# A change to a kernel

A Trainium2 kernel in Tile. Each change is traced through the code before it is run; then its result is given, and at the end why.

## The inputs

From the reference program:

~~~python
D_MODEL = 1024
BATCH = 1
SEQ = 512
DEPTH = 2
DEC_BATCH = 8
DEC_SEQ = 1
PAST_LEN = 2048
PAGE_SIZE = 128
EPS = 1e-6
D_A = D_MODEL
CONV_A_W = 3
D_SSM = 2 * D_MODEL
SSM_HEADDIM = 64
H_SSM = D_SSM // SSM_HEADDIM
G_SSM = 8
N_SSM = 128
SSM_CONV_W = 4
SSM_CONV_DIM = D_SSM + 2 * G_SSM * N_SSM
SSD_CHUNK = 128
H_ATT = 16
KV_ATT = 4
HD_ATT = 64
ROT_DIM = HD_ATT // 4
ROPE_THETA = 500000.0
WINDOW = 128
MEM_LEN = 256
X_H = 4
X_HD = D_MODEL // X_H
D_FF = 2816
FFN_CONV_W = 3
N_BRANCH = 3
IN_SIZES = (D_A, D_A, D_A, D_SSM, SSM_CONV_DIM, H_SSM, H_ATT * HD_ATT, KV_ATT * HD_ATT, KV_ATT * HD_ATT, N_BRANCH * D_MODEL)
IN_DIM = sum(IN_SIZES)
kernel_name = 'hybrid_gated_parallel_decoder_step'
~~~

The reference program's inputs, by name, type and shape:

~~~text
x_prompt: float32 [1, 512, 1024]
x_sample: float32 [8, 1, 1024]
mem_prompt: float32 [1, 256, 1024]
state_conv_a: float32 [2, 8, 2, 1024]
state_ssm_conv: float32 [2, 8, 3, 4096]
state_ssm: float32 [2, 8, 32, 64, 128]
cache_swa_k: float32 [2, 8, 128, 4, 64]
cache_swa_v: float32 [2, 8, 128, 4, 64]
cache_mem_k: float32 [2, 8, 256, 4, 256]
cache_mem_v: float32 [2, 8, 256, 4, 256]
state_ffn_conv: float32 [2, 8, 2, 2816]
norm_mix_pre: float32 [2, 1024]
norm_mix_post: float32 [2, 1024]
w_in: float32 [2, 1024, 13856]
conv_a_w: float32 [2, 3, 1024]
w_a_out: float32 [2, 1024, 1024]
ssm_conv_w: float32 [2, 4, 4096]
ssm_conv_b: float32 [2, 4096]
ssm_dt_bias: float32 [2, 32]
ssm_a_log: float32 [2, 32]
ssm_d: float32 [2, 32]
ssm_norm: float32 [2, 2048]
w_ssm_out: float32 [2, 2048, 1024]
attn_sinks: float32 [2, 16]
w_attn_out: float32 [2, 1024, 1024]
w_out: float32 [2, 1024, 1024]
norm_x_pre: float32 [2, 1024]
norm_x_post: float32 [2, 1024]
norm_mem: float32 [2, 1024]
w_xq: float32 [2, 1024, 1024]
w_xk: float32 [2, 1024, 1024]
w_xv: float32 [2, 1024, 1024]
w_xo: float32 [2, 1024, 1024]
norm_ffn_pre: float32 [2, 1024]
norm_ffn_post: float32 [2, 1024]
w_ffn_in: float32 [2, 1024, 5632]
ffn_conv_w: float32 [2, 3, 2816]
ffn_conv_b: float32 [2, 2816]
w_ffn_out: float32 [2, 2816, 1024]
~~~

## The kernel

This version passes the check below. Parts that the changes do not touch are left out, as marked.

~~~python
from contextlib import ExitStack
import numpy as np
import concourse.bass as bass
import concourse.bacc as bacc
import concourse.tile as tile
from concourse import bass_utils, mybir
F32 = mybir.dt.float32
F32R = mybir.dt.float32r
I32 = mybir.dt.int32
AF = mybir.ActivationFunctionType
ALU = mybir.AluOpType
AX = mybir.AxisListType
P = 128
D = 1024
SEQ = 512
NB = 8
DEPTH = 2
HALF = 260
# ... lines 19 to 39 left out
C_ID, C_U, C_ST, C_ONE, C_MASK, C_COS, C_SIN, C_SELB, C_SELR = 0, 128, 256, 384, 512, 768, 1288, 1808, 1936
NCST = 1940
SHMASK = [i + 8 if i < 8 else (i - 8 if i < 16 else i) for i in range(32)]
def weave(*streams):
    live = [[g, n, 0] for g, n in streams]
    while live:
        s = min(live, key=lambda v: (v[2] + 0.5) / v[1])
        try:
            next(s[0])
            s[2] += 1
        except StopIteration:
            live.remove(s)
def build(tc, I, O):
    nc = tc.nc
    cnt = [0]
    def nm(s):
        cnt[0] += 1
        return f"{s}_{cnt[0]}"
    with ExitStack() as es:
        cpool = es.enter_context(tc.tile_pool(name="cst", bufs=1))
        wpool = es.enter_context(tc.tile_pool(name="w", bufs=4))
        ckpool = es.enter_context(tc.tile_pool(name="ck", bufs=NCK))
        ldpool = es.enter_context(tc.tile_pool(name="ld", bufs=NLD))
        sm = es.enter_context(tc.tile_pool(name="sm", bufs=2))
        dpool = es.enter_context(tc.tile_pool(name="dr", bufs=3, space=bass.MemoryType.DRAM))
        psd = es.enter_context(tc.tile_pool(name="psd", bufs=2, space=bass.MemoryType.PSUM))
        pss = es.enter_context(tc.tile_pool(name="pss", bufs=4, space=bass.MemoryType.PSUM))
        def C(s, shape=(P, 2, HALF), dt=F32):
            return ckpool.tile(list(shape), dt, tag="ck", name=nm(s))
        def S(s, shape, bufs=2, dt=F32):
            return sm.tile(list(shape), dt, tag=s, name=nm(s), bufs=bufs)
        def M(s, shape, dt=F32):
            return sm.tile(list(shape), dt, tag="m1", name=nm(s), bufs=NM1)
        def LD(s, shape, dt=F32):
            return ldpool.tile(list(shape), dt, tag="ld", name=nm(s))
        def PD():
            return psd.tile([P, 2, 512], F32, tag="pd", name=nm("pd"))
        def PS(shape=(P, 512)):
            return pss.tile(list(shape), F32, tag="ps", name=nm("ps"))
        V = nc.vector
        A = nc.scalar
        G = nc.gpsimd
        PE = nc.tensor
        def act(out, in_, f, **kw):
            return A.activation(out, in_, f, **kw)
        def tt(out, a, b, op):
            return V.tensor_tensor(out=out, in0=a, in1=b, op=op)
        def stt(out, a, s, b, op0, op1):
            return V.scalar_tensor_tensor(out=out, in0=a, scalar=s, in1=b, op0=op0, op1=op1)
        def AV(t, hf=None):
            return t[:, :, :HALF] if hf is None else t[:, hf, :HALF]
        def PV(t, hf=None):
            if len(t.shape) == 2:
                return t[:, 0:256]
            return t[:, :, 0:256] if hf is None else t[:, hf, 0:256]
        def SV(t, hf=None):
            if len(t.shape) == 2:
                return t[:, 256:260]
            return t[:, :, 256:260] if hf is None else t[:, hf, 256:260]
        def QV(t, hf=None, off=0):
            if hf is None:
                return t[:, off:off + 512].rearrange("p (a b) -> p a b", a=2)
            return t[:, off + 256 * hf:off + 256 * hf + 256]
        def S8(t, hf=None):
            if hf is None:
# ... lines 105 to 111 stand in the diff
        ones = cst[:, C_ONE:C_ONE + P]
        mask = cst[:, C_MASK:C_MASK + 2 * P]
        cosT = cst[:, C_COS:C_COS + 520].rearrange("p (a b) -> p a b", a=2)
        sinT = cst[:, C_SIN:C_SIN + 520].rearrange("p (a b) -> p a b", a=2)
        selb = cst[0:8, C_SELB:C_SELB + P]
        selr = cst[:, C_SELR:C_SELR + 4]
        mhalf = cpool.tile([P, 6], F32, name="mhalf")
        V.memset(mhalf, -0.5)
        memg = cpool.tile([P, DEPTH, 8], F32, name="memg")
        nc.sync.dma_start(out=memg, in_=I["memg"])
        def load_w(ap, nk):
            raw = wpool.tile([P, 8, P], F32, tag="wr", name=nm("wr"), bufs=3)
            nc.sync.dma_start(out=raw[:, :nk], in_=ap)
            h = wpool.tile([P, 8, P], F32R, tag="wh", name=nm("wh"))
            l = wpool.tile([P, 8, P], F32R, tag="wl", name=nm("wl"))
            A.copy(h[:, :nk], raw[:, :nk])
            tt(l[:, :nk], raw[:, :nk], h[:, :nk].bitcast(F32), ALU.subtract)
            return h, l, nk
        def load_wg(ap, nk, gain):
            raw = wpool.tile([P, 8, P], F32, tag="wr", name=nm("wr"), bufs=3)
            nc.sync.dma_start(out=raw[:, :nk], in_=ap)
            w = wpool.tile([P, 8, P], F32, tag="wh", name=nm("wg"))
            for k in range(nk):
                act(w[:, k], raw[:, k], AF.Identity, scale=gain(k))
            return w
        def load_tile(ap, kt):
            return [load_w(ap[:, k0:min(kt, k0 + 8)], min(kt, k0 + 8) - k0) for k0 in range(0, kt, 8)]
        def mm3(w, xs, outs, first, last):
            h, l, nk = w
            for k in range(nk):
                xh, xl = xs[k]
                for i, (a, b) in enumerate(((h, xh), (h, xl), (l, xh))):
                    for ps, hf in outs:
                        PE.matmul(ps, a[:, k], b[:, hf], start=(first and k == 0 and i == 0),
                                  stop=(last and k == nk - 1 and i == 2))
        def dense(ap, xs):
            kt = len(xs)
            ps = PD()
            outs = [(ps[:, hf, :HALF], hf) for hf in range(2)]
            for k0 in range(0, kt, 8):
                k1 = min(kt, k0 + 8)
                mm3(load_w(ap[:, k0:k1], k1 - k0), xs[k0:k1], outs, k0 == 0, k1 == kt)
            return ps
        def window(aps, xs):
            kt = len(xs)
            ws = [load_tile(ap, kt) for ap in aps]
            for hf in range(2):
                for i, w in enumerate(ws):
                    ps = PS()
                    k = 0
                    for blk in w:
                        mm3(blk, xs[k:k + blk[2]], [(ps[:, :HALF], hf)], k == 0, k + blk[2] == kt)
                        k += blk[2]
                    yield i, ps, hf
        def split(x, s, scale=None):
            h = C(s + "h", dt=F32R)
            l = C(s + "l", dt=F32R)
            split_to(h, l, x, scale)
            return h, l
        def split_to(h, l, x, scale=None):
            if scale is None:
                A.copy(h, x)
                tt(l, x, h.bitcast(F32), ALU.subtract)
            else:
                act(h, x, AF.Copy if isinstance(scale, float) else AF.Identity, scale=scale)
                stt(l, x, scale, h.bitcast(F32), ALU.mult, ALU.subtract)
        def newton(ps, n, scale):
            ms = S("nms", (P, n), 4)
            y = S("ny", (P, n), 4)
            V.tensor_scalar(ms, ps, scale, EPS, ALU.mult, ALU.add)
            G.tensor_tensor(out=y, in0=ms, in1=mhalf[:, 0:n], op=ALU.pow)
            return y
# ... lines 184 to 192 stand in the diff
                                  start=True, stop=True)
# ... lines 194 to 204 stand in the diff
                self.n = {}
            def add(self, x, hf=None):
                if self.acc is None:
                    self.acc = C("acc")
                for h in ((None,) if hf is None else (hf,)):
                    first = not self.n.get(h if h is not None else 0)
                    if first:
                        act(AV(self.acc, h), x, AF.Square)
                    else:
                        sq = C("sq")
                        act(AV(sq, h), x, AF.Square)
                        tt(AV(self.acc, h), AV(self.acc, h), AV(sq, h), ALU.add)
                for h in ((0, 1) if hf is None else (hf,)):
                    self.n[h] = True
        def post(w, xs_, gain, src, keep, nwin, nxt=None, final=False):
            sums = Sum()
            mg = [None] * 8
            def evac(m, ps, hf):
                if mg[m] is None:
                    mg[m] = C("mg")
                v = ps[:, :HALF] if hf is not None else AV(ps)
                act(AV(mg[m], hf), v, AF.Identity, scale=gain(m))
                sums.add(v, hf)
# ... lines 228 to 231 left out
            for hf in range(2):
                for m in range(8):
                    xo[m][hf] = M("xo", (P, HALF))
# ... lines 235 to 237 left out
            sp = [(C("sph", dt=F32R), C("spl", dt=F32R)) for _ in range(8)] if nxt else None
            sq2 = Sum()
            rm, rm2 = {}, {}
            def stat(hf):
                rm[hf] = Rms(sums.acc, D, hf)
            def bulk(hf):
                for m in range(8):
                    x = AV(mg[m], hf)
                    E = G if final and m % 4 == 3 else V
                    E.tensor_tensor(out=x, in0=x, in1=AV(r, hf), op=ALU.mult)
# ... lines 248 to 250 left out
            def store():
                for m in range(8):
                    G.dma_start(out=keep[:, m], in_=mg[m])
            def squares(hf):
                for m in range(8):
                    sq2.add(AV(mg[m], hf), hf)
            def late():
                rm[1].spread(r)
# ... lines 259 to 261 left out
                rm2[0] = Rms(sq2.acc, D, 0)
# ... lines 263 to 266 left out
                rm2[1] = Rms(sq2.acc, D, 1)
                for m in range(8):
                    split_to(sp[m][0], sp[m][1], mg[m], nxt(m))
# ... lines 270 to 274 left out
            for n, (i, ps, hf) in enumerate(window([w[m] for m in range(8 - nwin, 8)], xs_)):
# ... lines 276 to 278 left out
                if n == nwin + 1:
                    rm[0].spread(r)
            if nwin == 1:
                yield
                rm[0].spread(r)
# ... lines 284 to 288 left out
            rm[1].spread(r)
# ... lines 290 to 293 left out
        def after_norm(aps, x, gain, late, evac):
            n = len(aps)
            ws = [load_wg(ap, 8, gain) for ap in aps]
            pd = None
            wait = []
            for j in range(2 * n):
                hf, i = divmod(j, n)
                if j < 4:
                    ps = PS()
                else:
                    pd = pd or PD()
                    ps = pd[:, j % 2]
                for k in range(8):
                    PE.matmul(ps[:, :HALF], ws[i][:, k], x[k][:, hf], start=(k == 0), stop=(k == 7))
                wait.append((i, ps, hf))
                next(late)
                while j >= n and wait and wait[0][2] == 0:
                    evac(*wait.pop(0))
            for v in wait:
                evac(*v)
        def drain(gen):
            while True:
                try:
                    next(gen)
                except StopIteration as e:
                    return e.value
        def load_x(src, k):
# ... lines 321 to 372 stand in the diff
                    for i in range(2):
                        k = 2 * kq + i
                        hv = h[:, 4 * i:4 * i + 4].rearrange("p a b -> p (a b)")
                        lv = l[:, 4 * i:4 * i + 4].rearrange("p a b -> p (a b)")
                        for mb in range(2):
                            for n, (a, b) in enumerate(((ms[k][0], hv), (ms[k][1], hv), (ms[k][0], lv))):
                                PE.matmul(ps[:, mb], a[:, mb * P:(mb + 1) * P], b, start=(k == 0 and n == 0),
                                          stop=(k == 7 and n == 2))
                    yield
                for mb in range(2):
                    t = C("vm", (P, 512))
# ... lines 384 to 396 stand in the diff
        for L in range(DEPTH):
            prm = cpool.tile([P, NPRM], F32, tag="prm", name=f"prm{L}")
            nc.sync.dma_start(out=prm, in_=I["prm"][L])
            def pc(name, i=0, n=1):
                o = PO[name] + i
                return prm[:, o:o + n]
            hw = cpool.tile([P, 160], F32, tag="hw", name=f"hw{L}")
            V.tensor_scalar(hw, prm[:, PO["ssmw"]:PO["ssmw"] + 160], 0.5, None, ALU.mult)
            hf_ = cpool.tile([P, 88], F32, tag="hf", name=f"hf{L}")
# ... lines 406 to 411 left out
                return hw[:, k * 32 + j:k * 32 + j + 1]
            def sb(j):
                return hw[:, 128 + j:129 + j]
            xin = []
            def mixer_input():
                sums = Sum()
                for k in range(8):
                    sums.add(x[k])
                    if k % 2:
                        yield
                r = C("r")
                rm = Rms(sums.acc, D, None)
                yield
                rm.spread(r)
                yield
                for k in range(8):
# ... lines 428 to 434 stand in the diff
            dd = C("dd", (64, 2, HALF))
            act(dd, ps[:64, :, :HALF], AF.Identity, bias=prm[:64, PO["dtb"]:PO["dtb"] + 1])
            na = C("na", (64, 2, HALF))
            stt(na, dd, -1.0, dd, ALU.mult, ALU.min)
            e = C("e", (64, 2, HALF))
            act(e, na, AF.Exp)
            V.tensor_scalar(na, e, 1.0, None, ALU.add)
# ... lines 442 to 446 left out
            def rope(t, scale, s):
                ps = win(t)
                qa = C(s + "a")
                act(qa, AV(ps), AF.Copy, scale=scale)
# ... lines 451 to 460 left out
            for p in range(2):
                G.dma_start(out=O["p_swa_k"][L, p], in_=kr[p][0][:, 384:512])
            tps = PS((P, 4, 64))
            for c in range(4):
                PE.transpose(tps[:, c], dd[:, c // 2, (c % 2) * P:(c % 2 + 1) * P], ident[:64, :64])
# ... lines 466 to 470 left out
            ps1 = PS((P, 4, P))
            PE.matmul(ps1[:, 0], Um, daf, start=True, stop=True)
            PE.matmul(ps1[:, 1], Sm_, daf, start=True, stop=True)
            PE.matmul(ps1[:, 2], ones, daf, start=True, stop=True)
# ... lines 475 to 480 left out
            ps1 = PS((32, 512))
# ... lines 482 to 485 left out
            csd = dpool.tile([32, 512], F32, tag="csd", name=nm("csd"))
            G.dma_start(out=csd, in_=csT)
# ... lines 488 to 490 left out
            ps1 = PS((8, 64))
            PE.transpose(ps1, dds.rearrange("p a b -> p (a b)"), ident[:64, :64])
            ddt = M("ddt", (8, 64))
            V.tensor_copy(ddt, ps1)
            ps1 = PS((P, 2, 8, 4))
            PE.matmul(ps1.rearrange("p a b c -> p (a b c)"), selb, ddt, start=True, stop=True)
            dsel = M("dsel", (P, 16, 4))
            tt(dsel, ps1.rearrange("p a b c -> p (a b) c"), selr.unsqueeze(1).to_broadcast([P, 16, 4]), ALU.mult)
            dsm = S("dsm", (P, 16), 1)
            V.tensor_reduce(dsm, dsel, AX.X, ALU.add)
            vtok = [C("vtok", (P, 2, 2, P)) for _ in range(2)]
            vss = M("vss", (8, 256))
            for p in range(2):
                ps = win(T_VV + p)
                vf = C("vf")
                A.copy(vf, AV(ps))
                G.dma_start(out=O["p_swa_v"][L, p], in_=vf[:, 1, P:2 * P])
                tp = PS((P, 4, P))
                for c in range(4):
                    PE.transpose(tp[:, c], vf[:, c // 2, (c % 2) * P:(c % 2 + 1) * P], ident)
# ... lines 511 to 578 left out
            def prompt_attention():
                def scores(p, i):
                    k0 = 0 if i == 0 else (i - 1) * P
                    nk = P if i == 0 else 2 * P
# ... lines 583 to 601 left out
                def soft(p, i, st):
                    k0, nk, mx, sE = st
# ... lines 604 to 609 left out
                    sums = S("sums", (P, 2, 2, 2))
# ... lines 611 to 623 left out
                def transp(p, i, st):
                    k0, nk, mx, sE = st
                    PT = {}
# ... lines 627 to 638 left out
                def values(p, i, st, PT):
                    k0, nk, mx, sE = st
                    nkb = nk // P
                    op = PS((P, 4, P))
                    for kb in range(nkb):
                        blk = (k0 // P) + kb
                        for ei in range(2):
                            PE.matmul(op[ei * 64:(ei + 1) * 64].rearrange("p a b -> p (a b)"),
                                      vtok[blk // 2][:, blk % 2, p, ei * 64:(ei + 1) * 64],
                                      PT[ei, kb].rearrange("p a b -> p (a b)"), start=(kb == 0), stop=(kb == nkb - 1))
                    for rr in range(4):
                        A.copy(oc[p * 4 + rr][:, i // 2, (i % 2) * P:(i % 2 + 1) * P], op[:, rr])
# ... lines 651 to 754 left out
            def ssm_dense(g):
                if g < 8:
                    stx = M("stx", (P, 4, 4, 8))
                    G.dma_start(out=stx[:, :, 0:3], in_=I["st_ssm"][L, :, 4 * g:4 * g + 4])
                    pst = M("pst", (P, 4, 3))
                    Bc = conv_tile(T_B + g, g, 2, stx, pst)
                    yield
                    Cc = conv_tile(T_C + g, g, 3, stx, pst)
                    yield
                    xs = []
                    for i in range(2):
                        xs.append(conv_tile(T_XS + 2 * g + i, g, i, stx, pst))
                        yield
                    G.dma_start(out=O["p_ssm_conv"][L, :, 4 * g:4 * g + 4], in_=pst)
                    G.dma_start(out=O["s_ssm_conv"][L, :, 4 * g:4 * g + 4], in_=stx[:, :, 1:4])
                    conv[g] = (stx, Bc, Cc, xs)
                if g > 0:
                    zs = []
                    zs_s = M("zs_s", (P, 2, 8))
                    for i in range(2):
                        ps = win(T_Z + 2 * (g - 1) + i)
                        th = C("zt")
                        act(th, AV(ps), AF.Tanh, scale=0.5)
                        stt(th, th, 1.0, AV(ps), ALU.add, ALU.mult)
                        A.copy(S8(zs_s[:, i]), SV(th))
                        zs.append(th)
                        yield
                    zsil[g - 1] = (zs, zs_s)
            def ssd(g):
# ... lines 784 to 787 left out
                E, csb, tok, hst = {}, {}, {}, {}
                def load(c):
                    csb[c] = C("csb", (P, 4, P))
                    nc.sync.dma_start(out=csb[c], in_=bass.AP(
                        tensor=csd.tensor, offset=csd.offset + 4 * g * 512 + c * P, ap=[[0, P], [512, 4], [1, P]]))
# ... lines 793 to 800 left out
                def turn(c):
                    cs_ = slice(c * P, (c + 1) * P)
                    tp = PS()
                    PE.transpose(tp[:, 0:P], Bc[:, cs_], ident)
                    PE.transpose(tp[:, P:2 * P], xs[0][:, cs_], ident)
                    PE.transpose(tp[:, 2 * P:3 * P], xs[1][:, cs_], ident)
                    cb = PS((P, P))
                    PE.matmul(cb, Bc[:, cs_], Cc[:, cs_], start=True, stop=True)
                    Bt = M("Bt", (P, P))
                    A.copy(Bt, tp[:, 0:P])
                    xd = M("xd", (P, 4, 64))
                    tt(xd, tp[:, P:3 * P].rearrange("p (a b) -> p a b", a=4),
                       dtok[:, c, hs4].unsqueeze(2).to_broadcast([P, 4, 64]), ALU.mult)
                    xdd = M("xdd", (P, 4, 64))
                    tt(xdd, xd, dec[:, c, hs4].unsqueeze(2).to_broadcast([P, 4, 64]), ALU.mult)
                    cbm = M("cbm", (P, P))
                    tt(cbm, cb, Um, ALU.mult)
                    tt(E[c], E[c], cbm.unsqueeze(1).to_broadcast([P, 4, P]), ALU.mult)
                    if c > 0:
                        tt(csb[c], csb[c], Cc[:, cs_].unsqueeze(1).to_broadcast([P, 4, P]), ALU.mult)
                    tok[c] = (Bt, xd, xdd)
                def outp(c):
                    cs_ = slice(c * P, (c + 1) * P)
                    Bt, xd, xdd = tok[c]
                    stp = PS((P, 256))
                    PE.matmul(stp, Bt, xdd.rearrange("p a b -> p (a b)"), start=True, stop=True)
                    yp = PS((P, 2, P))
                    for i in range(2):
# ... lines 829 to 831 left out
                        if c > 0:
                            for q in range(2):
                                PE.matmul(yp[q * 64:(q + 1) * 64, i], hst[c - 1][:, 2 * i + q],
                                          csb[c][:, 2 * i + q], start=False, stop=True)
                    hn = M("hst", (P, 4, 64))
                    if c == 0:
                        V.tensor_copy(hn.rearrange("p a b -> p (a b)"), stp)
                    else:
                        tt(hn, hst[c - 1], cd[:, c, hs4].unsqueeze(2).to_broadcast([P, 4, 64]), ALU.mult)
                        tt(hn, hn, stp.rearrange("p (a b) -> p a b", a=4), ALU.add)
                    hst[c] = hn
# ... lines 843 to 853 stand in the diff
                        outp(n - 2)
                    if 1 <= n < 5:
                        turn(n - 1)
                    yield
                G.dma_start(out=O["p_ssm"][L, g], in_=hst[3].rearrange("p a b -> p (a b)"))
            samp = {}
            def sample_a(g):
                stx = conv[g][0]
                cvs = M("cvs", (P, 4, 8))
                cvt = M("cvt", (P, 4, 8))
                for k in range(4):
                    dst = cvs if k == 0 else cvt
                    tt(dst, stx[:, :, k], hw[:, k * 32 + 4 * g:k * 32 + 4 * g + 4].unsqueeze(2).to_broadcast([P, 4, 8]),
                       ALU.mult)
                    if k:
                        tt(cvs, cvs, cvt, ALU.add)
                tt(cvs, cvs, hw[:, 128 + 4 * g:132 + 4 * g].unsqueeze(2).to_broadcast([P, 4, 8]), ALU.add)
# ... lines 871 to 873 left out
                for q in range(4):
                    hs = LD("hs", (P, 4, P))
                    nc.sync.dma_start(out=hs, in_=I["ssm"][L, g, :, 4 * q:4 * q + 4])
                    hss.append(hs)
                yield
                tp = PS((8, 4, P))
                for j in range(4):
                    PE.transpose(tp[:, j], cvs[:, j], ident)
                xst = C("xst", (8, 512))
                A.copy(xst, tp.rearrange("p a b -> p (a b)"))
                xsd = dpool.tile([8, 256], F32, tag="xsd", name=nm("xsd"))
# ... lines 885 to 887 left out
                ps1 = PS((P, 256))
                PE.matmul(ps1, selb, xst[:, 256:512], start=True, stop=True)
                BC = M("BC", (P, 2, P))
                A.copy(BC.rearrange("p a b -> p (a b)"), ps1)
# ... lines 892 to 894 left out
                for q in range(4):
# ... lines 896 to 900 left out
                    G.dma_start(out=O["s_ssm"][L, g, :, 4 * q:4 * q + 4], in_=hs)
                    tt(ot, hs, BC[:, 1:2].to_broadcast([P, 4, P]), ALU.mult)
# ... lines 903 to 905 left out
                ysd = dpool.tile([8, 256], F32, tag="ysd", name=nm("ysd"))
# ... lines 907 to 911 left out
            def sample_b(g):
                cvs, cvt, yst = samp[g]
                yT = PS((P, 2, 8))
                for j in range(2):
                    PE.transpose(yT[:, j], yst[:, j * P:(j + 1) * P], ident[:8, :8])
                for j in range(2):
                    stt(cvt[:, j], cvs[:, j], pc("dvec", 2 * g + j), yT[:, j], ALU.mult, ALU.add)
                zs, zs_s = zsil[g]
                tt(cvt[:, 0:2], cvt[:, 0:2], zs_s, ALU.mult)
                for j in range(2):
                    tt(PV(yz[2 * g + j]), PV(yz[2 * g + j]), PV(zs[j]), ALU.mult)
                for j in range(2):
                    V.tensor_copy(SV(yz[2 * g + j]), S8(cvt[:, j]))
                for j in range(2):
                    ysum.add(AV(yz[2 * g + j]))
                yield
            gts = []
            def gates():
# ... lines 930 to 961 stand in the diff
            rm = Rms(ysum.acc, 2048, None, 0.25)
            mixs = [None] * 8
            def y_b(m, ps, hf):
                v = AV(ps) if hf is None else ps[:, :HALF]
                g_, x_ = AV(gts[m], hf), AV(mix[m], hf)
                stt(g_, g_, 1.0, AV(rs, hf), ALU.add, ALU.mult)
                tt(g_, g_, v, ALU.mult)
                tt(x_, x_, g_, ALU.add)
                if mixs[m] is None:
                    mixs[m] = (C("mxh", dt=F32R), C("mxl", dt=F32R))
                split_to(AV(mixs[m][0], hf), AV(mixs[m][1], hf), x_, 0.5)
            for m in range(7):
                ps = dense(I["w_ssm_out"][L, m], yzs)
                if m == 0:
                    rm.spread(rs)
                y_b(m, ps, None)
            for i, ps, hf in window([I["w_ssm_out"][L, 7]], yzs):
                y_b(7, ps, hf)
            mkd, mvd = mem_dram
            qx = [C("qx", (P, 512)) for _ in range(8)]
            qz = M("qz", (P, 2, NB, 4, 4))
            G.memset(qz, 0.0)
            pz = [M("pz", (P, 2, 4, 4, 4)) for _ in range(2)]
            for t in pz:
                G.memset(t, 0.0)
            oxs = [None] * 8
            def xq_evac(m, ps, hf):
                h, i = divmod(m, 2)
                tt(QV(qx[m], hf), PV(r2, hf), PV(ps, hf), ALU.mult)
                tt(S8(qz[:, i, :, h, h], hf), SV(r2, hf), SV(ps, hf), ALU.mult)
            st = {}
            def load_mem(h):
                kt_ = C("km", (P, 2, 256))
                nc.sync.dma_start(out=kt_, in_=mkd[h])
                vt_ = C("vm", (P, 2, 256))
                for kb in range(2):
                    nc.sync.dma_start(out=vt_[:, kb], in_=mvd[kb, h // 2, :, (h % 2) * 256:(h % 2) * 256 + 256])
                st["mem", h] = (kt_, vt_)
            def p_scores(h):
                kt_, vt_ = st["mem", h]
                sE = []
                for q2 in range(2):
                    ps = PS((P, 2, 256))
                    for i in range(2):
                        qb = 2 * q2 + i
                        for kd in range(2):
                            PE.matmul(ps[:, i], qx[2 * h + kd][:, qb * P:(qb + 1) * P], kt_[:, kd],
                                      start=(kd == 0), stop=(kd == 1))
                    mx = S("xmx", (P, 2), 4)
                    sums = S("xsum", (P, 2), 4)
# ... lines 1012 to 1014 left out
                    for i in range(2):
                        act(t[:, i], ps[:, i], AF.Exp, scale=0.0625, bias=mx[:, i:i + 1],
                            accum_out=sums[:, i:i + 1])
                    V.reciprocal(sums, sums)
                    for i in range(2):
                        V.tensor_scalar(t[:, i], t[:, i], sums[:, i:i + 1], None, ALU.mult)
                    sE.append(t)
                st["sE", h] = sE
            def p_turn(h):
                sE = st["sE", h]
                PT = []
                for kb in range(2):
                    tp = PS((P, 4, P))
                    for qb in range(4):
                        PE.transpose(tp[:, qb], sE[qb // 2][:, qb % 2, kb * P:(kb + 1) * P], ident)
                    t = C("xPT", (P, 512))
                    if kb:
                        V.tensor_copy(t, tp.rearrange("p a b -> p (a b)"))
                    else:
                        A.copy(t, tp.rearrange("p a b -> p (a b)"))
                    PT.append(t)
                st["PT", h] = PT
            def p_out(h):
                kt_, vt_ = st["mem", h]
                PT = st["PT", h]
                for db in range(2):
                    ps = PS()
                    for kb in range(2):
                        PE.matmul(ps, vt_[:, kb, db * P:(db + 1) * P], PT[kb], start=(kb == 0), stop=(kb == 1))
                    oh, ol = C("oxh", dt=F32R), C("oxl", dt=F32R)
                    A.copy(PV(oh), QV(ps))
                    tt(PV(ol), QV(ps), PV(oh).bitcast(F32), ALU.subtract)
                    oxs[2 * h + db] = (oh, ol)
            def s_load(name, h, part):
                lst = []
                for b in range(4 * part, 4 * part + 4):
                    t = (LD if name == "mem_k" and (h, part) != (2, 0) else C)(name, (P, 2, 256))
                    nc.sync.dma_start(out=t, in_=I[name][L, b, :, 2 * h:2 * h + 2] if name == "mem_k"
                                      else I[name][L, b, h])
                    lst.append(t)
                st[name, h, part] = lst
            def s_mul(out, w, name, part, h):
                tiles = st.pop((name, h, part))
                for i in range(2):
                    for b in range(4):
                        PE.matmul(out[32 * b:32 * b + 4], w(i, b), tiles[b][:, i],
                                  start=(h == 0 and i == 0), stop=(h == 3 and i == 1))
            def s_scores(h, part):
                if h == 0:
                    st["sc", part] = PS((P, 256))
# ... lines 1065 to 1076 left out
            def s_turn(part):
                ps1 = PS((P, 2, 4, 32))
                for kb in range(2):
                    PE.transpose(ps1[:, kb].rearrange("p a b -> p (a b)"),
                                 st["pxs", part][:, kb * P:(kb + 1) * P], ident)
# ... lines 1082 to 1113 left out
            x, xss, r2, late = drain(post(I["w_out"][L], mixs, lambda m: pc("mixpost", m), x_src, keep, 3,
# ... lines 1115 to 1173 left out
            x, xss, r, late = drain(post(I["w_xo"][L], oxs, lambda m: pc("xpost", m), x_src, keep, 3,
# ... lines 1175 to 1177 left out
            G.dma_start(out=stf, in_=I["st_f"][L])
            G.dma_start(out=O["s_ffn_conv"][L, :, :, 0], in_=stf[:, :, 1])
# ... lines 1180 to 1185 left out
            def ffn_a(j, ps, hf):
                if j not in apb:
                    apb[j] = C("pb", (P, 514))
                    G.memset(apb[j][:, 0:2], 0.0)
# ... lines 1190 to 1199 left out
                G.tensor_copy(psf[:, j], pb[:, 512:514])
# ... lines 1201 to 1213 left out
            def ffn_sample(j0, j1):
# ... lines 1215 to 1217 left out
                for k in range(3):
                    dst = cf if k == 0 else cg
                    tt(dst, stf[:, j0:j1, k] if k < 2 else fnew[:, j0:j1],
                       hf_[:, 22 * k + j0:22 * k + j1].unsqueeze(2).to_broadcast([P, n, 8]), ALU.mult)
                    if k:
                        tt(cf, cf, cg, ALU.add)
                tt(cf, cf, hf_[:, 66 + j0:66 + j1].unsqueeze(2).to_broadcast([P, n, 8]), ALU.add)
# ... lines 1225 to 1229 left out
            wf = I["w_ffn_in"][L]
            def first(i, ps, hf):
                (ffn_a, ffn_g, ffn_a)[i]((0, 0, 1)[i], ps, hf)
            after_norm([wf[0], wf[NFF], wf[1]], x, lambda k: pc("ffnpre", k), late, first)
            for j in range(1, NFF):
# ... lines 1235 to 1243 left out
                if j == 18 and L < DEPTH - 1:
                    mem_dram = mem_scratch()
                    mkv = memory_kv(L + 1, *mem_dram)
                    next(mkv)
            ffn_sample(16, 22)
            for j in range(8, NFF):
                uss[j] = split(us[j], "u")
            G.dma_start(out=O["p_ffn_conv"][L], in_=psf)
            G.dma_start(out=O["s_ffn_conv"][L, :, :, 1], in_=fnew)
            last = L == DEPTH - 1
            keep = O["y"] if last else dpool.tile([P, 8, 2, HALF], F32, tag="x", name=nm("xd"))
            fin = post(I["w_ffn_out"][L], uss, lambda m: pc("ffnpost", m), x_src, keep, 1, final=last)
            if not last:
                for _ in range(2):
                    next(fin)
                    next(mkv)
            x = drain(fin)
            x_src = keep
_OUT_SHAPES = {
    "y": (P, 8, 2, HALF), "p_conv_a": (DEPTH, P, 8, 2), "p_ssm_conv": (DEPTH, P, 32, 3),
    "p_ssm": (DEPTH, 8, P, 256), "p_swa_k": (DEPTH, 2, P, P), "p_swa_v": (DEPTH, 2, P, P),
    "p_ffn_conv": (DEPTH, P, NFF, 2), "p_mem_k": (DEPTH, 4, P, 2, 256), "p_mem_v": (DEPTH, 256, D),
    "s_conv_a": (DEPTH, P, 8, 2, NB), "s_ssm_conv": (DEPTH, P, 32, 3, NB), "s_ssm": (DEPTH, 8, P, 16, P),
    "s_swa_k": (DEPTH, 2, P, NB, P), "s_swa_v": (DEPTH, P, NB, 256), "s_ffn_conv": (DEPTH, P, NFF, 2, NB),
}
def _tiles(w):
# ... lines 1270 to 1282 left out
def _toks(xp, xs):
# ... lines 1284 to 1287 left out
    return np.ascontiguousarray(t.reshape(2, HALF, n // P, P).transpose(3, 2, 0, 1))
def _consts():
# ... lines 1290 to 1302 left out
    cos = np.ones((64, 520), np.float32)
# ... lines 1304 to 1313 left out
def host_inputs(i):
    i = {k: np.asarray(v) for k, v in i.items()}
    f = np.float32
    d = {"cst": _consts()}
    d["x"] = _toks(i["x_prompt"][0], i["x_sample"][:, 0])
    d["mem"] = np.ascontiguousarray(i["mem_prompt"][0].reshape(256, 4, 2, P).transpose(3, 1, 2, 0))
# ... lines 1320 to 1322 left out
    w = np.concatenate([w[:, :, :9216], dt, dt, np.zeros((DEPTH, D, 64), f), w[:, :, 9248:10272][:, :, qp],
                        w[:, :, 10272:]], axis=2)
    d["w_in"] = _tiles(w)
    for n in ("w_a_out", "w_ssm_out", "w_out", "w_xq", "w_xk", "w_xo", "w_ffn_in", "w_ffn_out"):
# ... lines 1327 to 1369 left out
def host_outputs(o):
# ... lines 1371 to 1378 left out
    p_ssm = np.ascontiguousarray(
# ... lines 1380 to 1382 left out
    p_mem_k = np.ascontiguousarray(o["p_mem_k"].transpose(0, 4, 1, 3, 2).reshape(DEPTH, 1, 256, 4, 256))
    p_mem_v = o["p_mem_v"].reshape(DEPTH, 1, 256, 4, 256)
# ... lines 1385 to 1392 left out
def kernel(**inputs):
    nc = bacc.Bacc("TRN2", target_bir_lowering=False, num_devices=1)
    host = host_inputs(inputs)
    arrays, I, O = {}, {}, {}
    for n, a in host.items():
        arrays["in_" + n] = a
        I[n] = nc.dram_tensor("in_" + n, a.shape, mybir.dt.from_np(a.dtype), kind="ExternalInput").ap()
    for n, s in _OUT_SHAPES.items():
        O[n] = nc.dram_tensor("out_" + n, s, F32, kind="ExternalOutput").ap()
# ... lines 1402 to 1405 left out
~~~

## The check

Each version is built for the chip and then run in the instruction-level simulator with its race detector on. The run must end, and the outputs must be finite and agree with the reference within bounds. A version can fail by a data race, a semaphore race, a deadlock, NaN or inf, wrong values, a read of memory that it has not written, or a refusal by the build. The simulator fills memory that was never written with NaN and refuses most reads of bytes that still belong to an earlier tile. Tile gives a tile its slot at its first write; tiles of one tag take their slots in the order in which the code first writes them, while other ready work may be reordered; a deadlock over slots is found when the kernel is built. The race detector takes semaphore waits and drains, with what follows from them, as order. Queue order serves between TensorE's matmuls and transposes, except in the row-tile case below; on another engine it does not order a compute instruction's write after an earlier compute instruction's read, whatever the distance. It also counts as data races, when nothing orders them, two engines on one PSUM bank and 32-partition quadrant, reads included; two matmuls from different row tiles of one tiling mode into one bank and quadrant; and two Pool instructions in which different Q7 cores both read or both write the same 16 partitions, the cores being counted from each operand's start partition. A wait on an engine's compute instruction covers its earlier compute instructions. Most reads of SBUF or PSUM bytes last written under another tensor's name are refused, padding included.

## Change 1, to the kernel above

~~~diff
--- before.py
+++ after.py
@@ -105,7 +105,6 @@
                 return t.rearrange("p (a b) -> p a b", a=2)
             return t[:, 4 * hf:4 * hf + 4]
         cst = cpool.tile([P, NCST], F32, name="cst")
-        nc.sync.dma_start(out=cst, in_=I["cst"])
         ident = cst[:, C_ID:C_ID + P]
         Um = cst[:, C_U:C_U + P]
         Sm_ = cst[:, C_ST:C_ST + P]
@@ -184,9 +183,12 @@
         class Rms:
             def __init__(self, acc, dim, hf, scale=1.0):
                 self.halves = (0, 1) if hf is None else (hf,)
-                self.pd = PD()
                 n = 3 * len(self.halves)
-                ps = self.pd[:, 0, 400:400 + n]
+                if hf is None:
+                    ps = PS()[:, 0:n]
+                else:
+                    self.pd = PD()
+                    ps = self.pd[:, 0, 400:400 + n]
                 for i, h in enumerate(self.halves):
                     for j, c0 in enumerate((0, P, HALF - P)):
                         PE.matmul(ps[:, 3 * i + j:3 * i + j + 1], acc[:, h, c0:c0 + P], ones[:, 0:1],
@@ -194,11 +196,11 @@
                 self.y = newton(ps, n, scale / dim)
             def spread(self, r):
                 for i, h in enumerate(self.halves):
+                    ps = PS() if len(self.halves) == 2 else self.pd[:, h]
                     for j, (c0, c1) in enumerate(((0, P), (P, 2 * P), (2 * P, HALF))):
-                        PE.matmul(self.pd[:, h, c0:c1], self.y[:, 3 * i + j:3 * i + j + 1].to_broadcast([P, P]),
+                        PE.matmul(ps[:, c0:c1], self.y[:, 3 * i + j:3 * i + j + 1].to_broadcast([P, P]),
                                   ident[:, P - (c1 - c0):P], start=True, stop=True)
-                hf = self.halves[0] if len(self.halves) == 1 else None
-                A.copy(AV(r, hf), AV(self.pd, hf))
+                    A.copy(AV(r, h), ps[:, :HALF])
         class Sum:
             def __init__(self):
                 self.acc = None
@@ -321,52 +323,74 @@
             t = C("x")
             nc.sync.dma_start(out=t, in_=src[:, k])
             return t
-        def memory_kv(L, mkd, mvd):
+        def memory_kv(L, mkd, mvd, first=False):
             sums = None
             ms = []
+            mem = []
+            wg = []
             for q2 in range(2):
-                t = wpool.tile([P, 2, 2, 256], F32, tag="wr", name=nm("mem"), bufs=3)
-                nc.sync.dma_start(out=t, in_=I["mem"][:, 2 * q2:2 * q2 + 2])
-                for q in range(2):
-                    sq = C("msq", (P, 2, 256))
-                    act(sq, t[:, q], AF.Square)
-                    if sums is None:
-                        sums = sq
-                    else:
-                        tt(sums, sums, sq, ALU.add)
-                    h = LD("mh", (P, 2, 256), F32R)
-                    l = LD("ml", (P, 2, 256), F32R)
-                    for i in range(2):
-                        k = 4 * q2 + 2 * q + i
-                        split_to(h[:, i], l[:, i], t[:, q, i], memg[:, L, k:k + 1])
-                    ms += [(h[:, 0], l[:, 0]), (h[:, 1], l[:, 1])]
+                if first:
+                    t = [C("mem", (P, 2, 256)) for _ in range(2)]
+                    for q in range(2):
+                        nc.sync.dma_start(out=t[q], in_=I["mem"][:, 2 * q2 + q])
+                    wg.append(load_wg(I["w_xk"][L, q2], 8, lambda k: memg[:, L, k:k + 1]))
+                    mem += t
+                else:
+                    t = wpool.tile([P, 2, 2, 256], F32, tag="wr", name=nm("mem"), bufs=3)
+                    nc.sync.dma_start(out=t, in_=I["mem"][:, 2 * q2:2 * q2 + 2])
+                    mem += [t[:, 0], t[:, 1]]
+            if first:
+                nc.sync.dma_start(out=cst, in_=I["cst"])
+            for q in range(4):
+                sq = C("msq", (P, 2, 256))
+                act(sq, mem[q], AF.Square)
+                if sums is None:
+                    sums = sq
+                else:
+                    tt(sums, sums, sq, ALU.add)
+            for q in range(4):
+                h = LD("mh", (P, 2, 256), F32R)
+                l = LD("ml", (P, 2, 256), F32R)
+                for i in range(2):
+                    split_to(h[:, i], l[:, i], mem[q][:, i], memg[:, L, 2 * q + i:2 * q + i + 1])
+                ms += [(h[:, 0], l[:, 0]), (h[:, 1], l[:, 1])]
             yield
-            pd = PD()
+            pk = []
+            if first:
+                for i in range(2):
+                    ps = PS((P, 256))
+                    for k in range(8):
+                        PE.matmul(ps, wg[i][:, k], mem[k // 2][:, k % 2], start=(k == 0), stop=(k == 7))
+                    pk.append(ps)
+            pd = PS()
             for mb in range(2):
                 for i in range(2):
-                    PE.matmul(pd[:, 0, 400 + mb:401 + mb], sums[:, i, mb * P:(mb + 1) * P], ones[:, 0:1],
+                    PE.matmul(pd[:, 400 + mb:401 + mb], sums[:, i, mb * P:(mb + 1) * P], ones[:, 0:1],
                               start=(i == 0), stop=(i == 1))
-            ym = newton(pd[:, 0, 400:402], 2, 1.0 / D)
+            ym = newton(pd[:, 400:402], 2, 1.0 / D)
             yield
             for mb in range(2):
-                PE.matmul(pd[:, 0, mb * P:(mb + 1) * P], ym[:, mb:mb + 1].to_broadcast([P, P]), ident,
+                PE.matmul(pd[:, mb * P:(mb + 1) * P], ym[:, mb:mb + 1].to_broadcast([P, P]), ident,
                           start=True, stop=True)
             rm = S("rm", (P, 256), 1)
-            A.copy(rm, pd[:, 0, 0:256])
+            A.copy(rm, pd[:, 0:256])
             yield
-            for q in range(4):
+            def keys(q):
                 kt = C("km", (P, 2, 256))
                 for i in range(2):
-                    h, l, nk = load_w(I["w_xk"][L, 2 * q + i], 8)
-                    ps = PD()
-                    for k in range(8):
-                        for n, (a, b) in enumerate(((h, ms[k][0]), (h, ms[k][1]), (l, ms[k][0]))):
-                            PE.matmul(ps[:, 0, :256], a[:, k], b, start=(k == 0 and n == 0), stop=(k == 7 and n == 2))
-                    tt(kt[:, i], rm, ps[:, 0, :256], ALU.mult)
+                    if pk:
+                        ps = pk.pop(0)
+                    else:
+                        h, l, nk = load_w(I["w_xk"][L, 2 * q + i], 8)
+                        ps = PD()[:, 0, :256]
+                        for k in range(8):
+                            for n, (a, b) in enumerate(((h, ms[k][0]), (h, ms[k][1]), (l, ms[k][0]))):
+                                PE.matmul(ps, a[:, k], b, start=(k == 0 and n == 0), stop=(k == 7 and n == 2))
+                    tt(kt[:, i], rm, ps, ALU.mult)
                     yield
                 G.dma_start(out=O["p_mem_k"][L, q], in_=kt)
                 G.dma_start(out=mkd[q], in_=kt)
-            for ch in range(2):
+            def values(ch):
                 ps = PD()
                 for kq in range(4):
                     h, l, nk = load_w(I["w_xv"][L, ch, kq].rearrange("p a (b c) -> p (a b) c", c=P), 8)
@@ -384,13 +408,19 @@
                     act(t, ps[:, mb], AF.Copy, scale=ym[:, mb:mb + 1])
                     G.dma_start(out=O["p_mem_v"][L, mb * P:(mb + 1) * P, ch * 512:(ch + 1) * 512], in_=t)
                     G.dma_start(out=mvd[mb, ch], in_=t)
+            if first:
+                yield from keys(0)
+            for ch in range(2):
+                yield from values(ch)
+            for q in range(1 if first else 0, 4):
+                yield from keys(q)
         def mem_scratch():
             mkd = dpool.tile([4, P, 2, 256], F32, tag="mkd", name=nm("mkd"))
             mvd = dpool.tile([2, 2, P, 512], F32, tag="mvd", name=nm("mvd"))
             return mkd, mvd
         x_src = I["x"]
         mem_dram = mem_scratch()
-        mkv = memory_kv(0, *mem_dram)
+        mkv = memory_kv(0, *mem_dram, first=True)
         for _ in range(3):
             next(mkv)
         x = [load_x(x_src, k) for k in range(8)]
@@ -428,7 +458,9 @@
                     stt(x[k], x[k], pc("mixpre", k), r, ALU.mult, ALU.mult)
                     xin.append(split(x[k], "xi"))
                     yield
-            weave((mkv, 17), (mixer_input(), 14))
+            for _ in range(3):
+                next(mkv)
+            weave((mkv, 14), (mixer_input(), 14))
             def win(t):
                 return dense(I["w_in"][L, t], xin)
             ps = win(T_DT)
@@ -843,11 +875,12 @@
                     for i in range(2):
                         stt(ys[i][:, c // 2, (c % 2) * P:(c % 2 + 1) * P], xs[i][:, cs_], pc("dvec", 2 * g + i),
                             yp[:, i], ALU.mult, ALU.add)
+                load(0)
+                load(1)
+                yield
                 for n in range(6):
-                    if n == 0:
-                        load(0)
-                    if n < 3:
-                        load(n + 1)
+                    if n < 2:
+                        load(n + 2)
                     if n < 4:
                         decay(n)
                     if n >= 2:
@@ -930,32 +963,35 @@
                 for m in range(8):
                     gts.append(gate(T_GBT + m))
                     yield
-            sa_prev = None
+            sd = sa = sa_prev = sd_next = sa_next = None
+            def slot(g, n):
+                if sd:
+                    next(sd, None)
+                if n == 0 and sa_prev:
+                    drain(sa_prev)
+                if n in (0, 2, 3, 4, 5) and sa:
+                    next(sa)
+                if n == 2 and g >= 2:
+                    next(sample_b(g - 2))
             for g in range(9):
-                tiles = ssm_dense(g)
-                sd = ssd(g - 1) if g else iter(())
-                sa = sample_a(g - 1) if g else iter(())
-                n = 0
-                for n, _ in enumerate(tiles):
-                    next(sd, None)
-                    if n == 0 and sa_prev:
-                        drain(sa_prev)
-                    if n == 2 and g >= 2:
-                        next(sample_b(g - 2))
-                    if n in (0, 1, 3, 4, 5):
-                        next(sa, None)
+                n = -1
+                for n, _ in enumerate(ssm_dense(g)):
+                    slot(g, n)
+                    if n == 4:
+                        sd_next = ssd(g)
+                        next(sd_next)
+                    if n == 5:
+                        sa_next = sample_a(g)
+                        next(sa_next)
+                if g == 0:
+                    sd_next, sa_next = ssd(0), sample_a(0)
+                    next(sd_next)
+                    next(sa_next)
                 if g == 8:
-                    for n, _ in enumerate(gates()):
-                        next(sd, None)
-                        if n == 0:
-                            next(sample_b(6))
-                        else:
-                            next(sa, None)
-                        if n == 6:
-                            drain(sa)
-                else:
-                    drain(sd)
-                sa_prev = sa
+                    for m, _ in enumerate(gates()):
+                        slot(g, n + 1 + m)
+                    drain(sa)
+                sd, sa_prev, sa = sd_next, sa, sa_next
             drain(sample_b(7))
             yzs = [split(yz[j], "yz", hg[:, j:j + 1]) for j in range(16)]
             rs = C("rs")
~~~

### Trace

1. The hunks in order.
 - `cst`: its load leaves the top of `build`.
 - `Rms`: the two-half case takes statistics from a `PS()` bank. `spread` uses one `PS()` per half there, else `self.pd[:, h]`, with one `A.copy` per half.
 - `memory_kv`: a `first` mode has C-tagged `mem` tiles, two `load_wg` weights (tags wr, wh), the `cst` load, and early fp32 key matmuls into two PS banks `pk`. `pd` moves to PS. Values now come before most keys.
 - The call passes `first=True`.
 - Weave: three `next(mkv)`, then 14 steps.
 - `ssd`: loads 0 and 1 sit before a new `yield`; the loop loads 2 and 3.
 - Group loop: a `slot` function; `ssd(g)` and `sample_a(g)` start early; `drain(sd)` is removed.

2. Is `cst` read before its write? The views `ident`, `ones` and the rest are only slices. The DMA is traced in the first segment of `mkv`, inside `memory_kv` with `first`. The first reader is `ones[:, 0:1]` in the second segment, after the first `yield`. `memg` is loaded before the generator exists. The write precedes every printed read, under the same name.

3. The early keys. `load_wg` scales rows `k` of `w_xk` by `memg[:, L, k:k+1]`, which is the gain per contraction partition. `mem[k // 2][:, k % 2]` is chunk k: `I["mem"][:, 2*q2+q]` fills mem[2*q2+q]. Both operands are F32, output is [128, 256], one bank each. `keys(0)` pops pk[0] and pk[1] for i = 0 and 1 and multiplies by `rm`. Algebra and shapes agree with the split form.

4. PS slots at the start: pk takes two and `pd` one, so three of four. `pd` is freed by the `rm` copy in segment three, and pk in the two steps of `keys(0)`, both traced before the weave. Mixer `Rms` takes its PS only later. In the second layer `pd` is held over a `next(fin)` and leaves the other three PS slots. No cycle appears.

5. In `pd`, columns 400 and 401 are closed groups, one after the other. Later matmuls to columns 0:256 use `ym`, which depends on VectorE's read of 400:402, so the bank has no concurrent parties. In `spread`, half h writes ps[:, 0:128], 128:256 and 256:260, each start and stop, and `ps[:, :HALF]` is copied after. For one half, `self.pd[:, h]` goes to `AV(r, h)`, as before.

6. Step counts for `mkv`: 3 yields, then 8 key yields and 8 value yields, 19 in all. Three are consumed early, three more before the weave, which leaves 13 and a stop: 14. Non-first layers: the two wr tiles held together fit in bufs=3. `ym` is last read sooner than before, since values precede the remaining keys.

7. Is conv[g] set when `ssd(g)` starts at n == 4? `ssm_dense(g)` for g in 1..7 yields four times for conv tiles, sets `conv[g]`, then yields twice for z. So n runs 0..5, and conv[g] exists at n = 4. For g = 0 there are four yields, and `ssd(0)` starts after exhaustion. For g = 8 there are two yields and no start. This closes.

8. Does every `ssd` run to its end? The generator now reads `load(0)`, `load(1)`, `yield`, then `for n in range(6):` with a `yield` at the end of each trip, and after the loop `G.dma_start(out=O["p_ssm"][L, g], in_=hst[3]...)`. That is 7 yields, so the eighth `next` runs the store. The start, `next(sd_next)`, is one.

9. Trip g = 1 with sd = ssd(0): `slot(1, 0)` does `next(sd, None)` and runs loop trip 0, and so on to `slot(1, 5)`, which runs trip 5: `outp(3)`, then suspends at the trailing `yield`. That makes 7 nexts. No seventh slot exists, since `ssm_dense(1)` yields six times. Then `sd, sa_prev, sa = sd_next, sa, sa_next` drops ssd(0). The old code had `drain(sd)` here, which ran the store; the diff removes it and the only remaining drains are of `sa_prev`, `sa` and `sample_b(7)`.

10. Middle trip g = 4: ssd(3) likewise gets one early next and six slots, and is dropped before its store. Last trip g = 8: ssd(7) gets slots n = 0, 1, and then the eight yields of `gates()` give n = 2..9. The eighth next falls at n = 6, so the store for group 7 is issued. So groups 0 to 6 of `O["p_ssm"]` are stored in neither layer.

11. Is that output written elsewhere? The printed code names `O["p_ssm"]` only at that store; the host only transposes it. `outp(3)` does run, so ys and hence the other outputs keep their values. The missing part is 7 of 8 slabs per layer of an ExternalOutput that nothing writes; unwritten memory holds NaN. Lines 1402 to 1405 of `kernel` are left out, so a zero preset cannot be excluded, which would give wrong finite values.

12. Remaining places. `next(sa)` has no default: one start plus five slots need at least six yields in `sample_a`, whose later yields lie in left-out lines, so it stays undecided. `sample_b(g-2)` at n == 2 follows `drain(sa_prev)` at n == 0, and for g = 8 n = 2 is the first gate, giving sample_b(6). NCK and NLD are not shown, so slot pressure from earlier csb and hs loads cannot be totalled.

13. Weighing: the dropped store is certain on every schedule, because it is lost while the program is traced. No instruction in the kernel reads those bytes, so no race or read refusal comes from it. The forecast is a run that ends with `p_ssm` groups 0 to 6 never written, seen as NaN in the output; finite wrong values are the alternative if the output buffer is preset.

Verdict before the run: it produces NaN or inf (chance of passing: 4 in 100).

### Result

The version produced NaN or inf.

~~~text
output 0 (1, 512, 1024): relative error 2.931e-06 (under 2e-2 is asked for); farthest at (0, 355, 862): 1.62477445602417 for 1.624815821647644
output 1 (8, 1, 1024): relative error 2.269e-06 (under 2e-2 is asked for); farthest at (5, 0, 757): 0.11959125101566315 for 0.11956384778022766
output 2 (2, 1, 2, 1024): relative error 2.075e-06 (under 2e-2 is asked for); farthest at (1, 0, 0, 942): 2.483126401901245 for 2.4831082820892334
output 3 (2, 1, 3, 4096): relative error 1.557e-06 (under 2e-2 is asked for); farthest at (1, 0, 0, 2108): 1.3671188354492188 for 1.3671281337738037
output 4 (2, 1, 32, 64, 128): relative error nan (under 2e-2 is asked for); farthest at (0, 0, 0, 0, 0): nan for -0.01407628320157528; 458752 of 524288 elements are not finite
output 5 (2, 1, 128, 4, 64): relative error 1.544e-06 (under 2e-2 is asked for); farthest at (1, 0, 116, 3, 25): 2.2569868564605713 for 2.25697660446167
output 6 (2, 1, 128, 4, 64): relative error 1.530e-06 (under 2e-2 is asked for); farthest at (1, 0, 60, 3, 5): -1.3649723529815674 for -1.3649632930755615
output 7 (2, 1, 2, 2816): relative error 2.275e-06 (under 2e-2 is asked for); farthest at (1, 0, 0, 564): 0.06880606710910797 for 0.06879648566246033
output 8 (2, 1, 256, 4, 256): relative error 4.360e-07 (under 2e-2 is asked for); farthest at (1, 0, 205, 3, 109): 2.722498655319214 for 2.7225029468536377
output 9 (2, 1, 256, 4, 256): relative error 4.386e-07 (under 2e-2 is asked for); farthest at (0, 0, 107, 2, 18): 2.7128255367279053 for 2.7128219604492188
output 10 (2, 8, 2, 1024): relative error 1.320e-06 (under 2e-2 is asked for); farthest at (1, 7, 1, 423): 2.5726318359375 for 2.572650671005249
output 11 (2, 8, 3, 4096): relative error 7.482e-07 (under 2e-2 is asked for); farthest at (1, 0, 2, 842): 0.9928824305534363 for 0.9928907155990601
output 12 (2, 8, 32, 64, 128): relative error 1.577e-06 (under 2e-2 is asked for); farthest at (1, 5, 22, 6, 24): 3.03621768951416 for 3.0362441539764404
[cut]
~~~

## Trying a fix

Steps 9 and 10 found it. Output 4 is `p_ssm`; each slab holds 128 × 256 = 32768 elements, and 14 missing slabs make exactly the message's 458752. The repair can resume each suspended `ssd` once more before `sd` is rebound; `drain(sd)` there suits exhausted generators too.

~~~diff
--- before.py
+++ after.py
@@ -992,4 +992,6 @@
                         slot(g, n + 1 + m)
                     drain(sa)
+                if sd:
+                    drain(sd)
                 sd, sa_prev, sa = sd_next, sa, sa_next
             drain(sample_b(7))
~~~

After `slot(g, 5)` the generator waits at its last `yield`, so the drain traces only the store. At g = 8 it is already exhausted, and at g = 0 `sd` is None. The store keeps `hst[3]` in use slightly longer, after `sample_a(g)` has started, so pressure on the m1 tag is the new risk. The other outputs already agreed, and no race was reported, so a pass is likely. Chance of passing: 94 in 100.

The patched version passed the check.

The run confirms that the store is reached for every group and that no second fault that the check can see stood behind it; the patched version was not run on a chip. The message is cut after output 12, so "The other outputs already agreed" was shown only for the printed outputs; the pass covers the rest. The patch cures the fault and gives up nothing of the change: the early starts and `slot` stay. A single `next(sd, None)` in place of the drain, under the same `if sd`, would also reach the store, though no run tried it.

## Why change 1 failed

The deciding rule comes from the code: statements after a generator's last yield run only if it is resumed again. Before the change, `drain(sd)` at the end of every trip but the last ran whatever the slots had left, however many yields `ssd` had. The output would be incomplete on a chip too, because the program has no instruction that writes those slabs. What their bytes would hold there was not tried.

The trace in hindsight. The forecast was right. Steps 8 to 10 decided it, and their counts hold.

Step 4 places the hold of `pd` over a `next(fin)` in the second layer; it is traced in the trip `L` = 0, for the second layer's memory, and nothing turns on it.

Step 9's "the only remaining drains" is false beyond the group loop: `drain(post(...))` and `drain(fin)` remain, though none resumes an `ssd`.

Step 11's "the host only transposes it" rested on left-out lines. Its open doubt about a zero preset is settled by the NaN.

Step 12's doubts are settled as well: the run ended, so `next(sa)` never ran dry and no slot deadlock arose.

To carry over. When a change replaces a drain of a generator by a fixed number of steps, or adds a yield to a generator that is stepped so, count yields against resumptions for every instance, and check whether a statement after the last yield, such as an output store, is still reached.
